# A change to a kernel

A Trainium2 kernel in Tile. Each change is traced through the code before it is run; then its result is given, and at the end why.

## The inputs

From the reference program:

~~~python
D_MODEL = 1024
BATCH = 1
SEQ = 256
DEPTH = 1
GRID_W = 64
CTX_LEN = 256
HEAD_DIM = 64
N_Q_HEADS = 8
N_KV_HEADS = 2
Q_GROUP = N_Q_HEADS // N_KV_HEADS
ATT_Q_W = N_Q_HEADS * HEAD_DIM
ATT_KV_W = N_KV_HEADS * HEAD_DIM
Q_BLOCK = 128
ROPE_THETA = 10000.0
ROPE_AXIS_DIM = HEAD_DIM // 2
HY_W = D_MODEL // 4
HY_ORDER = 2
HY_SHORT = 3
HY_BANDS = 16
HY_EMB = 2 * HY_BANDS + 1
HY_FFN = 64
HY_DECAY_TARGET = 1e-2
HY_DECAY_SHORT_PCT = 0.3
HY_DECAY_LONG_PCT = 1.5
FN_GROUPS = 4
FN_GROUP_W = D_MODEL // 16
FN_W = FN_GROUPS * FN_GROUP_W
MIX_W = ATT_Q_W + HY_W + FN_W
N_BRANCH = 3
OFF_Q = 0
OFF_K = OFF_Q + ATT_Q_W
OFF_V = OFF_K + ATT_KV_W
OFF_HY = OFF_V + ATT_KV_W
OFF_FN = OFF_HY + (HY_ORDER + 1) * HY_W
OFF_GATE = OFF_FN + FN_W
IN_W = OFF_GATE + N_BRANCH * D_MODEL
N_EXPERTS = 16
EXPERT_FF = 2 * D_MODEL
CAPACITY_FACTOR = 2
EPS = 1e-6
DEPTH_2 = 2
RWKV_WIDTH = D_MODEL // 4
RWKV_HEADS = RWKV_WIDTH // HEAD_DIM
RWKV_DECAY_LORA = 64
RWKV_ICLR_LORA = 64
MLA_V = 64
def setup_inputs(seed=0):
    out = dict(first_inputs(seed))
    for name, value in second_inputs(seed + 1).items():
        if name != "x":
            out[name + "_2"] = value
    return out
def setup_inputs(seed=0):
    import zlib
    import numpy as np
    out = dict(_drawn_inputs(seed))
    spreads = {}
    factors = {'ctx': 3.986,
     'norm1_g': 5.975,
     'norm2_g': 6.934,
     'q_gain': 8.0,
     'k_gain': 8.0,
     'hy_short_b': 7.852,
     'hy_f_b1': 6.227,
     'hy_f_b2': 5.088,
     'hy_f_freq': 8.0,
     'rwkv_w_up_2': 8.0,
     'rwkv_a_up_2': 3.103,
     'rwkv_k_k_2': 5.522,
     'rwkv_k_a_2': 5.595,
     'rwkv_ln_g_2': 8.0,
     'rwkv_ln_b_2': 8.0,
     'mla_q_norm_g_2': 8.0,
     'mla_kv_norm_g_2': 8.0,
     'ret_gn_g_2': 7.663}
    for name, (base, spread) in spreads.items():
        noise = np.random.default_rng([zlib.crc32(name.encode()), seed]).standard_normal(out[name].shape)
        drawn = base * np.exp(spread * noise) if base else spread * noise
        out[name] = jnp.asarray(drawn.astype(out[name].dtype))
    for name, factor in factors.items():
        out[name] = (out[name] * factor).astype(out[name].dtype)
    return out
~~~

## The kernel

This version passes the check below. Parts that the changes do not touch are left out, as marked.

~~~python
import math
from contextlib import ExitStack
import numpy as np
import concourse.bass as bass
import concourse.tile as tile
from concourse import mybir
from concourse._compat import with_exitstack
F32 = mybir.dt.float32
F32R = mybir.dt.float32r
I32 = mybir.dt.int32
AF = mybir.ActivationFunctionType
OP = mybir.AluOpType
AX = mybir.AxisListType
PSUM = bass.MemoryType.PSUM
# ... lines 15 to 47 left out
    same = i[:, None] // 16 == i[None, :] // 16
# ... lines 49 to 93 left out
    row = np.repeat(np.arange(4, dtype=f4), 64)
# ... lines 95 to 125 left out
        return self.pool.tile(shape, dt, tag=self.tag, name=name, bufs=self.bufs)
def _setup(ctx, tc, I):
    K = Ctx()
    nc = tc.nc
    K.tc, K.nc, K.I = tc, nc, I
    K.const = ctx.enter_context(tc.tile_pool(name="const", bufs=1))
    K.wp = ctx.enter_context(tc.tile_pool(name="w", bufs=3))
    K.keep = ctx.enter_context(tc.tile_pool(name="keep", bufs=1))
    K.cols = ctx.enter_context(tc.tile_pool(name="cols", bufs=1))
    K.ps = ctx.enter_context(tc.tile_pool(name="ps", bufs=1, space=PSUM))
    K.flip = 0
    cg = K.const.tile([128, _CG.shape[1]], F32, name="cg")
    nc.sync.dma_start(out=cg, in_=I["cg"])
    K.cg = cg
    K.cz = None
# ... lines 141 to 144 left out
    K.G = G
    K.ident = G("ident")
    K.eps = lambda i: cg[:, _OFFG["eps"][0] + i:_OFFG["eps"][0] + i + 1]
    def psum(shape, name="ps"):
        return K.ps.tile(shape, F32, tag="ps", name=name, bufs=2)
    K.psum = psum
    def psuma(shape, name="pa"):
        return K.ps.tile(shape, F32, tag="pa", name=name, bufs=2)
    K.psuma = psuma
    K.dense = 0
    def psumd(shape, name="pd", own=None):
        if own is None:
            own, K.dense = K.dense % 4 == 3, K.dense + 1
        return K.ps.tile(shape, F32, tag="pr" if own else "pd", name=name, bufs=1 if own else 3)
    K.psumd = psumd
    K.psumc = lambda shape, name="pc": psumd(shape, name, False)
    K.psumr = lambda shape, name="pr": psumd(shape, name, True)
    def mm(out, lhsT, rhs, start=True, stop=True, **kw):
        nc.tensor.matmul(out=out, lhsT=lhsT, rhs=rhs, start=start, stop=stop, **kw)
    K.mm = mm
# ... lines 165 to 168 left out
    K.mm3 = mm3
    def tr(out, in_, k=128):
        nc.tensor.transpose(out=out, in_=in_, identity=K.ident[0:k, 0:k])
    K.tr = tr
    K.rings = [(K.wp, 3)]
    K.turn = 0
# ... lines 175 to 184 left out
    K.wload = wload
# ... lines 186 to 191 left out
    K.split_w = split_w
# ... lines 193 to 195 left out
    K.split_to = split_to
    return K
def _ring(K, es, name, n):
    K.rings.append((es.enter_context(K.tc.tile_pool(name=name, bufs=n)), n))
    K.turn = 0
    es.callback(K.rings.pop)
def _sin(K, pool, out, ang, shape, cosine=False):
# ... lines 203 to 214 left out
def _gemv(K, pool, w, bcol, cs, who, out, plus=None, psum=None):
    nc = K.nc
    psum = psum or K.psum
    ps = psum([128, 512], "gemv")
# ... lines 219 to 239 left out
    K.nc.gpsimd.dma_start(out=t, in_=c.rearrange("(u n) -> u n", u=1).to_broadcast([128, 1024]))
    K.nc.scalar.activation(out=t, in_=t, func=AF.Silu)
    return t
def _gemv_by_vector(K, w, bcol, row, out, plus=False):
# ... lines 244 to 256 left out
    def __init__(self, K, tmp, x, zero=None, scale=None, psum=None):
        self.K, self.tmp, self.x, self.zero, self.scale, self.n = K, tmp, x, zero, scale, 0
        self.ps = (psum or K.psum)([128, 64], "stat")
    def add(self, kk):
        K = self.K
        q = self.tmp.tile([128, 256], F32, name="sqx")
        K.nc.scalar.activation(out=q, in_=self.x[:, kk, :], func=AF.Square, bias=0.0 if self.zero is None else self.zero,
                               scale=1.0 if self.scale is None else self.scale[:, kk:kk + 1])
# ... lines 265 to 269 left out
        K = self.K
        r = pool.tile([128, 64], F32, tag="rstd", name="rstd", bufs=1)
        K.nc.scalar.activation(out=r, in_=self.ps, func=AF.Sqrt, bias=K.eps(0))
        K.nc.vector.reciprocal(out=r, in_=r)
        return _spread(K, r)
    def by_token(self, pool):
        K = self.K
        m = pool.tile([128, 64], F32, name="mean")
        K.nc.scalar.activation(out=m, in_=self.ps, func=AF.Copy)
        ps = K.psum([128, 2], "means")
# ... lines 280 to 282 left out
        K.nc.scalar.activation(out=r, in_=ps, func=AF.Sqrt, bias=K.eps(0))
        K.nc.vector.reciprocal(out=r, in_=r)
        return r
def _spread(K, r):
    ps = K.psum([128, 256], "rstds")
    for g in range(4):
        K.mm(ps[:, 64 * g:64 * g + 64], K.G("s16")[:, 2 * g:2 * g + 1].to_broadcast([128, 128]), r, skip_group_check=True)
    return ps
def _stat(K, pool, x, tmp=None):
# ... lines 292 to 297 left out
    K.nc.scalar.activation(out=z, in_=after, func=AF.Sqrt, scale=0.0)
    return z
def _modulated(K, pool, x, r, sc, sh, hi, lo, ks):
    nc = K.nc
    for kk in ks:
        t = pool.tile([128, 256], F32, tag="mod", name="mod", bufs=4)
        nc.vector.scalar_tensor_tensor(out=t, in0=x[:, kk, :], scalar=sc[:, kk:kk + 1], in1=r, op0=OP.mult, op1=OP.mult)
        nc.scalar.activation(out=hi[:, kk, :], in_=t, func=AF.Identity, bias=sh[:, kk:kk + 1])
        nc.vector.scalar_tensor_tensor(out=lo[:, kk, :], in0=t, scalar=sh[:, kk:kk + 1], in1=hi[:, kk, :].bitcast(F32), op0=OP.add, op1=OP.subtract)
def _dense(K, w, order, hi, lo, each, cut=1024):
    po = [K.psumd([128, 2, 256], "do") for _ in range(4)]
# ... lines 309 to 323 left out
def _add_gated(K, x, g, stat=None):
# ... lines 325 to 332 left out
    if K.dbg and name in K.dbg:
        K.nc.sync.dma_start(out=K.dbg[name], in_=ap)
# ... lines 335 to 342 left out
        ps = K.psum([128, 2, 256], "bc")
# ... lines 344 to 350 left out
def _phase_a(K, x, cs2, md, colv, wr, es_b):
    nc, tc, I = K.nc, K.tc, K.I
    with ExitStack() as es8:
        K.sp = es8.enter_context(tc.tile_pool(name="split", bufs=3, side="right"))
        p8 = es8.enter_context(tc.tile_pool(name="p8", bufs=1, side="right"))
        b8 = lambda name, dt=F32, shape=(128, 8, 256): p8.tile(list(shape), dt, tag="b8", name=name, bufs=8)
        o_hi, o_lo = _mixer_parts(K, x, cs2, colv, md, wr, p8, b8)
        _ring(K, es_b, "w2", 10)
        return _project(K, x, o_hi, o_lo, md, wr, b8("sqr"))
def _mixer_parts(K, x, cs2, colv, md, wr, p8, b8):
    nc, tc, I, G = K.nc, K.tc, K.I, K.G
    with ExitStack() as es:
        pl = es.enter_context(tc.tile_pool(name="pl", bufs=1))
        _ring(K, es, "w1", 1)
        es_a = es.enter_context(ExitStack())
        pa = es_a.enter_context(tc.tile_pool(name="pa", bufs=1))
        b2 = lambda name, shape=(128, 2, 256): pa.tile(list(shape), F32, tag="b2", name=name, bufs=4)
        b4 = lambda name, shape: pl.tile(list(shape), F32, tag="b4", name=name, bufs=1)
        p4 = lambda name, shape: pl.tile(list(shape), F32, tag="p4", name=name, bufs=3)
# ... lines 370 to 385 left out
        xt = b8("xt", shape=(128, 2, 1024))
# ... lines 387 to 389 left out
        cx = b8("cx", shape=(128, 2, 1024))
# ... lines 391 to 414 left out
        nc.gpsimd.dma_start(out=hb, in_=I["hy_bias"][0].rearrange("(u o) c -> u (o c)", u=1).to_broadcast([128, 512]))
        gains = pa.tile([128, 2, 64], F32, name="gains")
        nc.gpsimd.dma_start(out=gains[:, 0, :], in_=I["q_gain"].to_broadcast([128, 64]))
        nc.gpsimd.dma_start(out=gains[:, 1, :], in_=I["k_gain"].to_broadcast([128, 64]))
# ... lines 419 to 421 left out
        rxc = p4("rxc", (128, 2, 256))
        rx, rc_ = rxc[:, 0, :], rxc[:, 1, :]
        xc = b8("xc")
        ps = K.psuma([64, 256], "hf1")
# ... lines 426 to 431 left out
        ps = K.psuma([64, 256], "hf2")
# ... lines 433 to 442 left out
        hw = b8("hw", shape=(128, 2, 1024))
        win = A("win", 2)
        for t in range(2):
            for d in range(2):
                ps = K.psuma([128, 2, 256], "hf3")
                K.mm(ps.rearrange("p a b -> p (a b)"), h2[:, t * 128:(t + 1) * 128], fw3[:, d * 512:(d + 1) * 512])
                nc.vector.tensor_tensor(out=hw[:, t, d * 512:(d + 1) * 512].rearrange("p (o c) -> p o c", o=2), in0=ps,
                                        in1=win[:, t:t + 1, :].to_broadcast([128, 2, 256]), op=OP.mult)
        nc.vector.memset(hw[0:1, 0, 512:1024], 0.0)
        ab = b8("ab", shape=(128, 2, 1024))
        nc.scalar.activation(out=ab, in_=hw, func=AF.Abs)
        _gemv(K, t2, wm[:, 0:1024], cv[:, 32:40], cs, 2, shc, psum=K.psumd)
        ps = K.psuma([128, 128], "hsum")
# ... lines 456 to 461 left out
        ps = K.psuma([128, 512], "hinv")
        for g in range(4):
            K.mm(ps[:, g * 128:(g + 1) * 128], G("s16")[:, 2 * g:2 * g + 1].to_broadcast([128, 128]), rq, skip_group_check=True)
        rn = b2("rn", (128, 512))
        nc.scalar.activation(out=rn, in_=ps, func=AF.Copy)
        pq = b8("pqf", shape=(128, 2, 2, 512))
# ... lines 468 to 474 left out
        for f in range(2):
            ps = K.psuma([128, 512], "S1p")
# ... lines 477 to 480 left out
            ps = K.psuma([128, 512], "S2p")
# ... lines 482 to 485 left out
        ps = K.psuma([128, 512], "S3p")
# ... lines 487 to 492 left out
        hh = b8("hh", F32R)
        hl = b8("hl", F32R)
        ch = b8("ch", F32R)
        cl = b8("cl", F32R)
        pq_ = [K.psumd([128, 512], "pq") for _ in range(2)]
        pkv = [K.psumd([128, 2, 256], "pkv") for _ in range(2)]
        for i in range(4):
# ... lines 500 to 502 left out
            for a in range(2):
                kk = 2 * i + a
                wh, wl = K.split_w(w[:, a, :], [128, 768])
                for t in range(2):
                    tk = slice(t * 128, (t + 1) * 128)
# ... lines 508 to 510 left out
                    l = (ch[:, kk, tk], cl[:, kk, tk])
                    K.mm3(pkv[t][:, 1, :], l, (wh[:, 512:768], wl[:, 512:768]), start=False, stop=(kk == 7), skip_group_check=True)
        nc.sync.dma_start(out=ca[:, na:], in_=I["ca"][:, na:])
        qk = b8("qk", shape=(128, 2, 12, 64))
        va = pl.tile([128, 4, 128], F32, name="va")
        for t in range(2):
            nc.scalar.activation(out=qk[:, t, 0:8, :].rearrange("p a b -> p (a b)"), in_=pq_[t], func=AF.Copy)
            nc.scalar.activation(out=qk[:, t, 8:10, :].rearrange("p a b -> p (a b)"), in_=pkv[t][:, 0, 0:128], func=AF.Copy)
            nc.scalar.activation(out=va[:, t, :], in_=pkv[t][:, 0, 128:256], func=AF.Copy)
            nc.scalar.activation(out=qk[:, t, 10:12, :].rearrange("p a b -> p (a b)"), in_=pkv[t][:, 1, 0:128], func=AF.Copy)
            nc.vector.tensor_copy(out=va[:, 2 + t, :], in_=pkv[t][:, 1, 128:256])
# ... lines 522 to 534 stand in the diff
                    pe = pl.tile([128, 512], F32, tag="pe", name="pe", bufs=2)
                    nc.scalar.activation(out=pe, in_=ps, func=AF.Exp, scale=0.125, bias=mx[:, 0:1], accum_out=mx[:, 1:2])
                    nc.vector.reciprocal(out=mx[:, 1:2], in_=mx[:, 1:2])
                    nc.scalar.activation(out=pe, in_=pe, func=AF.Copy, scale=mx[:, 1:2])
                    pt = K.psuma([128, 4, 128], "pt")
                    for j in range(4):
                        K.tr(pt[:, j, :], pe[:, j * 128:(j + 1) * 128])
                    nc.scalar.activation(out=pT[:, :, t * 128:(t + 1) * 128], in_=pt, func=AF.Copy)
            po = K.psuma([128, 256], "po")
            g = hp // 2
            for j in range(4):
                for i in range(2):
                    K.mm(po[64 * i:64 * i + 64, :], va[:, j, g * 64:(g + 1) * 64], pts[i][:, j, :], start=(j == 0), stop=(j == 3),
                         skip_group_check=True)
            K.split_to(o_hi[:, hp, :], o_lo[:, hp, :], po)
        def vec(i, to, plus=None, psum=None):
            _gemv(K, t2, wm[:, i * 1024:(i + 1) * 1024], cv[:, 32 + 8 * i:40 + 8 * i], cs, 1, md[:, to:to + 1, :], plus, psum)
        sq = b8("sq", shape=(128, 2, 12, 64))
        ss = pa.tile([128, 2, 12], F32, name="ssq")
        nc.scalar.activation(out=sq, in_=qk, func=AF.Square)
        nc.vector.tensor_reduce(out=ss, in_=sq, axis=AX.X, op=OP.add)
        nc.scalar.activation(out=ss, in_=ss, func=AF.Sqrt, scale=1.0 / 64, bias=K.eps(0))
# ... lines 557 to 565 stand in the diff
            nc.vector.tensor_tensor(out=q3, in0=q3, in1=ss[:, t, :].rearrange("p (h u) -> p h u", u=1).to_broadcast([128, 12, 64]), op=OP.mult)
            nc.vector.tensor_tensor(out=q3[:, 0:8, :], in0=q3[:, 0:8, :], in1=gains[:, 0:1, :].to_broadcast([128, 8, 64]), op=OP.mult)
            nc.vector.tensor_tensor(out=q3[:, 8:12, :], in0=q3[:, 8:12, :], in1=gains[:, 1:2, :].to_broadcast([128, 4, 64]), op=OP.mult)
            uv = q3[:, 0:10, :].rearrange("p h (i two) -> p h i two", two=2)
            u0, u1 = uv[:, :, :, 0], uv[:, :, :, 1]
            cb = rc[:, t:t + 1, :].to_broadcast([128, 10, 32])
            sb = rs[:, t:t + 1, :].to_broadcast([128, 10, 32])
            ro = p4("ro", (128, 10, 64))
            rv = ro.rearrange("p h (i two) -> p h i two", two=2)
            tm = pa.tile([128, 10, 32], F32, tag="rt", name="rt", bufs=1)
            nc.vector.tensor_tensor(out=rv[:, :, :, 0], in0=u0, in1=cb, op=OP.mult)
# ... lines 577 to 580 left out
            nc.vector.tensor_tensor(out=tm, in0=u1, in1=cb, op=OP.mult)
            nc.vector.tensor_tensor(out=rv[:, :, :, 1], in0=rv[:, :, :, 1], in1=tm, op=OP.add)
            for d in range(2):
                nc.vector.tensor_copy(out=kd[:, t, :, d, :], in_=ro[:, 8:10, :])
                nc.vector.tensor_copy(out=kd[:, 2 + t, :, d, :], in_=q3[:, 10:12, :])
            ps = K.psuma([128, 4, 128], "qTp")
            for j in range(4):
                K.tr(ps[:, j, :], ro[:, 2 * j:2 * j + 2, :].rearrange("p a b -> p (a b)"))
            nc.scalar.activation(out=qT[:, :, t * 128:(t + 1) * 128], in_=ps, func=AF.Copy)
        for g in range(2):
# ... lines 591 to 599 stand in the diff
            w = K.wload([128, 2, 768], win_[i * 256:(i + 1) * 256, 768:1536].rearrange("(a p) n -> p a n", p=128))
            for a in range(2):
                kk = 2 * i + a
                wh, wl = K.split_w(w[:, a, :], [128, 768])
                for n in range(6):
                    s = slice(n * 128, (n + 1) * 128)
                    K.mm3(phy[n // 2][:, n % 2, :], (wh[:, s], wl[:, s]), (hh[:, kk, :], hl[:, kk, :]),
                          start=(kk == 0 and n % 2 == 0), stop=(kk == 7), skip_group_check=True)
        pfn = K.psumd([128, 2, 256], "pfn")
        w = K.wload([128, 8, 256], win_[:, 1536:1792].rearrange("(a p) n -> p a n", p=128))
        for i in range(2):
            wh, wl = K.split_w(w[:, 4 * i:4 * i + 4, :], [128, 4, 256])
            for a in range(4):
                kk = 4 * i + a
                for t in range(2):
                    tk = slice(t * 128, (t + 1) * 128)
                    K.mm3(pfn[:, t, :], (hh[:, kk, tk], hl[:, kk, tk]), (wh[:, a, :], wl[:, a, :]),
                          start=(kk == 0 and t == 0), stop=(kk == 7), skip_group_check=True)
        hyT = b8("hyT", shape=(128, 6, 256))
# ... lines 619 to 633 left out
        vec(2, 3, None, K.psuma); nc.vector.tensor_scalar(out=md[:, 3, :], in0=md[:, 3, :], scalar1=0.5, scalar2=None, op0=OP.mult)
# ... lines 635 to 644 left out
        ps = K.psum([128, 2, 256], "fm2")
# ... lines 646 to 653 left out
        def conv_spec(src, o):
            pA = K.psum([128, 2, 256], "cA")
            pB = K.psum([128, 2, 256], "cB")
            for f in range(2):
                for t in range(2):
                    K.mm(pA[:, f, :], fwd[:, t, f * 128:(f + 1) * 128], src[:, t, :], start=(t == 0), stop=(t == 1), skip_group_check=True)
# ... lines 660 to 663 left out
            oc = slice(o * 256, (o + 1) * 256)
# ... lines 665 to 667 left out
            nc.vector.tensor_tensor(out=xa, in0=pA, in1=S1[:, :, oc], op=OP.mult)
            nc.vector.tensor_tensor(out=xb, in0=pA, in1=S2[:, :, oc], op=OP.mult)
# ... lines 670 to 677 left out
        ps = K.psum([128, 2, 256], "y1")
# ... lines 679 to 686 left out
        ps = K.psum([128, 2, 256], "y2")
# ... lines 688 to 697 left out
        def vec_steps(i, to, row):
            yield from _gemv_by_vector(K, I["w_mod_t"][i - 4], cv[:, 32 + 8 * i:40 + 8 * i], row, md[:, to:to + 1, :], i == 4)
            if i == 2:
                nc.vector.tensor_scalar(out=md[:, to, :], in0=md[:, to, :], scalar1=0.5, scalar2=None, op0=OP.mult)
            if i == 4:
                nc.vector.tensor_tensor(out=md[:, to, :], in0=md[:, to, :], in1=cw[:, 32:40], op=OP.mult)
        def asides():
            row = _silu_row(K, b4("crow", (128, 1024)), I["c"][0])
            for i, to in ((4, 1), (5, 2)):
                yield from vec_steps(i, to, row)
# ... lines 708 to 714 left out
        merged = _merge(K, hh, hl, o_hi, o_lo, b8, {2: lambda: (attend(3), roomier()), 1: lambda: None, 0: lambda: None}, aside)
        for _ in aside:
# ... lines 717 to 719 left out
def _merge(K, hh, hl, o_hi, o_lo, b8, after, aside):
    nc, I = K.nc, K.I
    win_ = I["w_in"][0]
    mT = b8("mT")
    def add(br, sg, j, py):
        js = slice(2 * j, 2 * j + 2)
# ... lines 726 to 732 left out
    for br, chunks in ((2, (6, 7)), (1, (4, 5)), (0, (0, 1, 2, 3))):
        pg = [K.psumd([128, 2, 256], "pg") for _ in range(4)]
        for i in range(4):
            w = K.wload([128, 2, 1024], win_[i * 256:(i + 1) * 256, 1792 + br * 1024:2816 + br * 1024].rearrange("(a p) n -> p a n", p=128))
            for a in range(2):
                kk = 2 * i + a
                wh, wl = K.split_w(w[:, a, :], [128, 1024])
                for _ in range(2):
                    next(aside, None)
                for n in range(8):
                    s = slice(n * 128, (n + 1) * 128)
# ... lines 744 to 746 left out
        sg = b8("sg")
        if br == 0:
            hi, lo = b8("m_hi", F32R), b8("m_lo", F32R)
        for j in range(4):
            nc.scalar.activation(out=sg[:, 2 * j:2 * j + 2, :], in_=pg[j], func=AF.Tanh, scale=0.5)
        py = [K.psumd([128, 2, 256], "py") for _ in range(4)]
        for i in range(len(chunks) // 2):
# ... lines 754 to 756 left out
            for step in ([(0, 1)] if last else [(0,), (1,)]):
                ws = [K.split_w(w[:, a, :], [128, 1024]) for a in step]
                for n in range(8):
                    s = slice(n * 128, (n + 1) * 128)
# ... lines 761 to 771 left out
class Router:
    def __init__(self, K, squares, x, wr, md, zero):
        nc = K.nc
        self.K, self.squares, self.x, self.wr, self.zero, self.n = K, squares, x, wr, zero, 0
        ps = K.psum([128, 16], "lgc")
        for kk in range(8):
            K.mm(ps, md[:, 0, kk:kk + 1].to_broadcast([128, 128]), wr[:, kk, :], start=(kk == 0), stop=(kk == 7))
        self.const = K.cols.tile([128, 16], F32, name="lgc")
        nc.vector.tensor_copy(out=self.const, in_=ps)
        nc.vector.tensor_tensor(out=wr, in0=wr, in1=md[:, 1, :].rearrange("p (k u) -> p k u", u=1).to_broadcast([128, 8, 16]), op=OP.mult)
        self.ps = K.psum([48, 256], "lg")
    def add(self, kk):
        K = self.K
        q = self.squares[:, kk, :]
        K.nc.scalar.activation(out=q, in_=self.x[:, kk, :], func=AF.Square, bias=self.zero)
# ... lines 787 to 790 left out
def _routing(K, pa, x, router, md, xg, half, ow):
    nc = K.nc
    both = pa.tile([48, 256], F32, name="lgs")
    nc.vector.tensor_copy(out=both, in_=router.ps)
    pts = {}
    for t in range(2):
        for j in range(2):
            pt = pts[t, j] = K.psumd([128, 4, 128], "xt")
# ... lines 799 to 821 left out
    ps = K.psum([16, 256], "affT")
# ... lines 823 to 826 left out
    for (t, j), pt in pts.items():
        js = slice(j * 512, (j + 1) * 512)
# ... lines 829 to 839 left out
    mk = wk
    nc.vector.tensor_scalar(out=mk, in0=wk, scalar1=0.0, scalar2=None, op0=OP.is_lt)
    po = pa.tile([16, 256], F32, name="pos")
    nc.vector.tensor_tensor_scan(out=po, data0=mk, data1=mk, initial=0.0, op0=OP.add, op1=OP.max)
    nc.vector.tensor_tensor(out=po, in0=po, in1=mk, op=OP.mult)
    ps = K.psum([128, 2, 16], "posT")
# ... lines 846 to 850 left out
    def gather(g, psum):
        es = slice(8 * g, 8 * g + 8)
        io = K.G("iota").rearrange("p (u s) -> p u s", u=1).to_broadcast([128, 8, 32])
        for t in range(2):
            nc.vector.tensor_tensor(out=oh[:, t, es], in0=io, op=OP.is_equal,
                                    in1=pt[:, t, es].rearrange("p (e u) -> p e u", u=1).to_broadcast([128, 8, 32]))
        for j in range(2):
            ps = [psum([128, 2, 256], "xg") for _ in range(2)]
# ... lines 859 to 878 left out
def _phase_b(K, x, md, fg, router, es_b):
    nc, tc, I = K.nc, K.tc, K.I
    with ExitStack() as es:
# ... lines 882 to 897 left out
        with tc.tile_pool(name="pr", bufs=1, side="right") as pr:
# ... lines 899 to 956 left out
        both = pool.tile([128, 64], F32, tag="rstd", name="both", bufs=1)
# ... lines 958 to 961 left out
        both = _spread(K, both)
# ... lines 963 to 980 left out
def _second_setup(K, pa, ss, cs2, invf):
    nc, I, pc = K.nc, K.I, K.cols
    S = Ctx()
    S.col, S.mod = [], []
    for l in range(2):
# ... lines 986 to 995 left out
        ps = K.psum([128, 128], "rows2T")
# ... lines 997 to 1006 left out
        S.mod.append(pc.tile([128, 9, 8], F32, name=f"mod{l}"))
# ... lines 1008 to 1022 left out
    _sin(K, ss, S.cos, ang, [128, 2, 48], cosine=True)
# ... lines 1024 to 1029 left out
    ps = K.psum([128, 2, 128], "rtabT")
# ... lines 1031 to 1049 left out
    def __init__(self, K, pc, x, r, scale, shift, rest=lambda: None):
        self.a = (K, Shared(pc, "t2", NC2), x, r, scale, shift)
        self.rest = rest
        self.hi = pc.tile([128, 8, 256], F32R, tag="b8", name="hh", bufs=2)
        self.lo = pc.tile([128, 8, 256], F32R, tag="b8", name="hl", bufs=2)
# ... lines 1055 to 1062 left out
        K.sp = es.enter_context(tc.tile_pool(name="split2", bufs=3))
# ... lines 1064 to 1066 left out
        row = _silu_row(K, pf.tile([128, 1024], F32, name="crow"), K.I["c_2"][0]) if vs else None
# ... lines 1068 to 1107 left out
        for _ in aside:
# ... lines 1109 to 1111 left out
        rings, K.rings = K.rings, K.rings[1:]
        h = after(st)
        K.rings = rings
# ... lines 1115 to 1132 left out
def _mix(K, pc, x, l, S, h, after):
    nc, tc, I = K.nc, K.tc, K.I
    w_in = I["w_in_2"][l]
    with ExitStack() as es:
        K.sp = es.enter_context(tc.tile_pool(name="split3", bufs=2))
        pm = es.enter_context(tc.tile_pool(name="pm0", bufs=1))
        P = Ctx()
        P.pool = pm
        tag = lambda pool, t, n: lambda name, shape=(128, 2, 256), dt=F32: pool.tile(list(shape), dt, tag=t, name=name, bufs=n)
        P.c2, P.c4, P.c8 = tag(pc, "t2", NC2), tag(pm, "c4", NC4), tag(pm, "c8", 3)
# ... lines 1143 to 1169 left out
        def shift(n0, nf, pz, zp):
            to = lambda n: zs[:, n, :] if n < 7 else zwa[:, n - 7, :]
# ... lines 1172 to 1244 left out
            R.oh = pc.tile([128, 8, 256], F32R, tag="b8", name="oh", bufs=2)
            R.ol = pc.tile([128, 8, 256], F32R, tag="b8", name="ol", bufs=2)
# ... lines 1247 to 1253 left out
def _retention(K, P, l, S, R):
# ... lines 1255 to 1265 left out
    qT = P.m2("rqT")
    kz = P.m4("rkz", (128, 2, 2, 256))
# ... lines 1268 to 1270 left out
        ps = K.psumr([128, 2, 256], "rT")
# ... lines 1272 to 1285 left out
    for hp in range(2):
        es_ = []
        for i in range(2):
            h = 2 * hp + i
# ... lines 1290 to 1295 left out
            for st in range(2):
                K.mm(ps[:, st, :], kz[:, hp, i, st * 128:(st + 1) * 128], qT[:, hp, :], skip_group_check=True)
            nc.vector.scalar_tensor_tensor(out=e, in0=ps, scalar=0.125, in1=e, op0=OP.mult, op1=OP.mult)
            es_.append(e)
            yield
        ps = K.psumr([128, 256], "rpy")
        for st in range(2):
            for i in range(2):
                h = 2 * hp + i
                K.mm(ps[64 * i:64 * i + 64, :], zv[:, st, h * 64:(h + 1) * 64], es_[i][:, st, :], start=(st == 0), stop=(st == 1), skip_group_check=True)
        nc.scalar.activation(out=y[:, hp, :], in_=ps, func=AF.Copy)
# ... lines 1307 to 1316 left out
    ps = psum([128, 512], "mean")
# ... lines 1318 to 1321 left out
    ps = _inverse_norm(K, alloc, K.G("bdm"), sq, psum, K.eps(eps_i))
    nc.vector.tensor_tensor(out=yf, in0=yf, in1=ps, op=OP.mult)
def _inverse_norm(K, alloc, sums, sq, psum, eps=None):
    nc = K.nc
    ps = psum([128, 128], "var")
# ... lines 1327 to 1335 left out
    ps = psum([128, 512], "ivb")
    for g in range(4):
        for h in range(2):
            K.mm(ps[64 * h:64 * h + 64, g * 128:(g + 1) * 128], K.G("s16")[:, 2 * g + h:2 * g + h + 1].to_broadcast([128, 64]), r, skip_group_check=True)
    return ps
def _latent(K, P, l, S, R):
    nc, I = K.nc, K.I
# ... lines 1343 to 1367 left out
    for ks in ((3, 4), (0, 1), (2,)):
        yield
        ps = K.psuma([128, 2, 256], "cT")
# ... lines 1371 to 1380 left out
    ps = K.psuma([128, 2, 128], "kpT")
# ... lines 1382 to 1387 left out
    sc = float(np.float32(96.0 ** -0.5))
    for g in range(2):
        kT = P.m4("kT", (128, 4, 256))
        nc.gpsimd.tensor_copy(out=kT[64:128], in_=kr[64:128].to_broadcast([64, 4, 256]))
        wt = K.wload([128, 2, 512], I["mla_w_ukv_2"][l][:, g * 512:(g + 1) * 512].rearrange("(a p) n -> p a n", p=128))
        ws = [K.split_w(wt[:, a, :], [128, 512]) for a in range(2)]
        pk = [K.psumc([128, 2, 256], "pk") for _ in range(2)]
        for a in range(2):
            for h in range(4):
                hs = slice(h * 128, h * 128 + 64)
# ... lines 1398 to 1403 left out
        for t in range(2):
            tk = slice(t * 128, (t + 1) * 128)
# ... lines 1406 to 1410 left out
        qT = P.m4("qT", (128, 4, 256))
        wt = K.wload([128, 3, 384], I["mla_w_uq_2"][l][:, g * 384:(g + 1) * 384].rearrange("(a p) n -> p a n", p=128))
        pq = [K.psumc([128, 2, 256], "pq") for _ in range(2)]
# ... lines 1414 to 1423 left out
        for j in range(2):
            js = slice(2 * j, 2 * j + 2)
            nc.scalar.activation(out=qT[0:64, js, :], in_=pq[j][0:64], func=AF.Copy)
            nc.vector.tensor_tensor(out=qT[64:128, js, :], in0=pq[j][64:128],
                                    in1=S.tab[64:128].rearrange("p (u t) -> p u t", u=1).to_broadcast([64, 2, 256]), op=OP.mult)
        for hp in range(2):
            yield
            pT = [P.m2(f"mpT{i}", (128, 2, 256)) for i in range(2)]
            for t in range(2):
                yield
                psc = K.psuma([128, 2, 256], "msc")
                for i in range(2):
                    K.mm(psc[:, i, :], qT[:, 2 * hp + i, t * 128:(t + 1) * 128], kT[:, 2 * hp + i, :], skip_group_check=True)
                mx = P.pool.tile([128, 4], F32, tag="mmx", name="mmx", bufs=3)
                nc.vector.tensor_reduce(out=mx[:, 0:2], in_=psc, axis=AX.X, op=OP.max)
                nc.vector.tensor_scalar(out=mx[:, 0:2], in0=mx[:, 0:2], scalar1=-sc, scalar2=None, op0=OP.mult)
                pe = P.m2("mpe")
                for i in range(2):
                    nc.scalar.activation(out=pe[:, i, :], in_=psc[:, i, :], func=AF.Exp, scale=sc, bias=mx[:, i:i + 1], accum_out=mx[:, 2 + i:3 + i])
# ... lines 1443 to 1445 left out
                pt = K.psuma([128, 4, 128], "mpt")
# ... lines 1447 to 1449 left out
                for i in range(2):
                    nc.scalar.activation(out=pT[i][:, :, t * 128:(t + 1) * 128], in_=pt[:, 2 * i:2 * i + 2, :], func=AF.Copy)
            yield
            po = K.psuma([128, 256], "mpo")
            for k in range(2):
                for i in range(2):
                    K.mm(po[64 * i:64 * i + 64, :], v[:, k, 4 * g + 2 * hp + i, :], pT[i][:, k, :], start=(k == 0), stop=(k == 1), skip_group_check=True)
            n = 2 + 2 * g + hp
# ... lines 1458 to 1463 left out
def _rwkv(K, P, l, S, zs, zwa, res):
    nc, I, G = K.nc, K.I, K.G
    col = S.col[l]
    V, SC, GP = nc.vector, nc.scalar, nc.gpsimd
    c2, c4, c8 = P.c2, P.c4, P.c8
    r, k, v = zs[:, 0:2, :], zs[:, 2:4, :], zs[:, 4:6, :]
    HF = (slice(0, 64), slice(64, 128))
    psd = (K.psum, K.psum)
    up = c2("up")
    for j, nm in enumerate(("rwkv_w_up_2", "rwkv_a_up_2")):
        GP.dma_start(out=up[:, j, :], in_=I[nm][l].rearrange("d r c -> (d r) c"))
    lz = c4("lz", (128, 2, 2, 256))
    GP.memset(lz, 0.0)
    for d in range(2):
        SC.activation(out=lz[HF[d], 0, d, :], in_=zwa[HF[d], 0, :], func=AF.Tanh)
        SC.activation(out=lz[HF[d], 1, d, :], in_=zwa[HF[d], 1, :], func=AF.Copy)
    gl = zs[:, 6, :]
    SC.activation(out=gl, in_=gl, func=AF.Tanh, scale=0.5)
    V.tensor_scalar(out=gl, in0=gl, scalar1=0.5, scalar2=0.5, op0=OP.mult, op1=OP.add)
    tw = c4("tw", (128, 2, 2, 256))
    ta = c4("ta", (128, 2, 2, 256))
    for j, dst, c0 in ((0, tw, 9), (1, ta, 13)):
        for d in range(2):
            ps = psd[d]([128, 2, 256], "wup")
            for ct in range(2):
                K.mm(ps[:, ct, :], up[:, j, ct * 128:(ct + 1) * 128], lz[:, j, d, :], skip_group_check=True)
            for ct in range(2):
                i = c0 + 2 * d + ct
                SC.activation(out=dst[:, d, ct, :], in_=ps[:, ct, :], func=AF.Tanh, scale=0.5, bias=col[:, i:i + 1])
# ... lines 1493 to 1495 left out
    for d in range(2):
        for sgn in (-1.0, 1.0):
            F = P.pool.tile([128, 8, 65], F32, tag="ff", name="ff", bufs=4)
            GP.memset(F[:, :, 0:1], 0.0)
            SC.activation(out=F[:, :, 1:65], in_=tw[:, d].rearrange("p c (n s) -> p (c n) s", s=64), func=AF.Exp, scale=sgn * 0.5 * EHALF,
                          bias=K.eps(3 if sgn < 0 else 5))
            V.tensor_tensor_scan(out=fl(F), data0=fl(F), data1=G("d1"), initial=0.0, op0=OP.mult, op1=OP.add)
            Fs.append(F)
        yield
    kk = c2("kk")
    for ct in range(2):
        SC.activation(out=kk[:, ct, :], in_=k[:, ct, :], func=AF.Copy, scale=col[:, 17 + ct:18 + ct])
    sq = c2("sq")
    SC.activation(out=sq, in_=kk, func=AF.Square)
    kkf = kk.rearrange("p a b -> p (a b)")
    ps = _inverse_norm(K, c2, G("bd1"), sq.rearrange("p a b -> p (a b)"), K.psum)
    V.tensor_tensor(out=kkf, in0=kkf, in1=ps, op=OP.mult)
    kkh = c2("kkh", (128, 512))
    SC.activation(out=kkh, in_=kkf, func=AF.Copy, scale=-0.5)
# ... lines 1515 to 1517 left out
    vz = c4("vz", (128, 4, 2, 128))
    GP.memset(vz[0:64, :, 0, :], 0.0)
    GP.memset(vz[64:128, :, 1, :], 0.0)
    ps = K.psum([128, 4, 128], "vt")
    for s in range(4):
        for par in range(2):
            K.mm(ps[HF[1 - par], s, :], v[:, s // 2, (2 * (s % 2) + par) * 64:(2 * (s % 2) + par + 1) * 64], K.ident, skip_group_check=True)
    for par in range(2):
        SC.activation(out=vz[HF[1 - par], :, par, :], in_=ps[HF[1 - par]], func=AF.Copy)
    D = [Ctx(), Ctx()]
    def prepare(d):
        o = D[d]
        F, Fi = Fs[2 * d], Fs[2 * d + 1]
        E, Fc, Fv = pr(F[:, :, 0:64]), pr(F[:, :, 1:65]), pr(Fi[:, :, 1:65])
        nka = c2("nka", (128, 512))
        V.scalar_tensor_tensor(out=nka, in0=ta[:, d].rearrange("p a b -> p (a b)"), scalar=1.0, in1=kkh, op0=OP.add, op1=OP.mult)
        km = c2("km")
        for ct in range(2):
            SC.activation(out=km[:, ct, :], in_=ta[:, d, ct, :], func=AF.Identity, scale=col[:, 114 + ct:115 + ct], bias=col[:, 116 + ct:117 + ct])
        V.tensor_tensor(out=km, in0=km, in1=k, op=OP.mult)
        o.KR = c4("KR", (128, 2, 4, 2, 64))
        V.tensor_tensor(out=o.KR[:, 0], in0=ch(kk), in1=(E if d == 0 else Fv), op=OP.mult)
        V.tensor_tensor(out=o.KR[:, 1], in0=ch(r), in1=(Fc if d == 0 else Fv), op=OP.mult)
        o.KB = c4("KB", (128, 4, 2, 2, 64))
        nk4 = nka.rearrange("p (s par t) -> p s par t", par=2, t=64)
        for par in range(2):
# ... lines 1544 to 1589 stand in the diff
                for par in range(2):
                    K.tr(ps[:, s, par, :], o.KB[:, 2 * j + s, par].rearrange("p a t -> p (a t)"))
            for hf in range(2):
                SC.activation(out=o.KA[:, hf, 2 * j:2 * j + 2, :, 64:128], in_=ps[:, :, :, 64 * hf:64 * hf + 64], func=AF.Copy)
        yield
        o.X = c4("X", (128, 2, 4, 128))
        ps = psd[d]([128, 4, 128], "pX")
        for s in range(4):
            K.tr(ps[:, s, :], o.KR[:, 0, s].rearrange("p par t -> p (par t)"))
        for hf in range(2):
            SC.activation(out=o.X[:, hf, :, 64:128], in_=ps[:, :, 64 * hf:64 * hf + 64], func=AF.Copy)
        ps = psd[d]([128, 2, 4, 64], "AV")
        for par in range(2):
            for hf in range(2):
                for s in range(4):
                    K.mm(ps[HF[par], hf, s, :], o.AK[:, hf, s, par, :], vz[:, s, par, 64 * hf:64 * hf + 64], skip_group_check=True)
        SC.activation(out=o.X[:, :, :, 0:64], in_=ps, func=AF.Copy)
    i2 = lambda name, shape, n=1: P.pool.tile(list(shape), F32, tag=name, name=name, bufs=n)
    def invert(d):
        o = D[d]
        C = i2("iC", (128, 16, 8))
        V.tensor_reduce(out=C.rearrange("p c s -> p s c"), in_=o.Lm.rearrange("p s (b c) -> p s c b", b=4), axis=AX.X, op=OP.add)
        Nt = c2("iN", (128, 16, 2, 16))
        V.transpose(out=Nt.rearrange("p c b r -> p (c b r)"), in_=C.rearrange("p c (s u) -> p c s u", u=1).to_broadcast([128, 16, 8, 4]))
# ... lines 1614 to 1616 left out
        V.tensor_scalar(out=Ns, in0=Nt[:, :, 0, :], scalar1=sel[:, 0:1], scalar2=None, op0=OP.mult)
        V.scalar_tensor_tensor(out=Ns, in0=Nt[:, :, 1, :], scalar=sel[:, 1:2], in1=Ns, op0=OP.mult, op1=OP.add)
        o.Ns = Ns
        o.T = P.pool.tile([128, 8, 16], F32, tag="iT", name="iT", bufs=2)
        V.tensor_copy(out=o.T, in_=G("tid").rearrange("p (a b) -> p a b", a=8))
    def eliminate(d, i):
# ... lines 1623 to 1625 left out
        V.tensor_tensor(out=tm[:, :, 0:n], in0=o.Ns[:, lo:lo + n, j:j + 1].rearrange("p c u -> p u c").to_broadcast([128, 8, n]),
                        in1=o.T[:, :, j:j + 1].to_broadcast([128, 8, n]), op=OP.mult)
        V.tensor_tensor(out=o.T[:, :, lo:lo + n], in0=o.T[:, :, lo:lo + n], in1=tm[:, :, 0:n], op=OP.subtract)
    def place(d):
# ... lines 1630 to 1632 left out
        for b in range(2):
            V.tensor_scalar(out=W[:, :, b, :], in0=o.T, scalar1=sel[:, b:b + 1], scalar2=None, op0=OP.mult)
        Wt = i2("iX", (128, 8, 8, 2, 2))
        V.transpose(out=Wt.rearrange("p r s b x -> p (r s b x)"), in_=W.rearrange("p r b c -> p (r b c)"))
        Tc = i2("iY", (128, 8, 2, 8))
        tv = Tc.rearrange("p s x r -> p r s x")
        for x_ in range(2):
            V.tensor_tensor(out=tv[:, :, :, x_], in0=Wt[:, :, :, 0, x_], in1=Wt[:, :, :, 1, x_], op=OP.add)
        o.TT = c4("TT", (128, 8, 2, 64))
        tc_ = Tc.rearrange("p s x r -> p s (x r)").rearrange("p s (u c) -> p s u c", u=1)
        for par in range(2):
            pmv = G("pm").rearrange("p (par b) -> p par b", par=2)[:, par].rearrange("p (u b w) -> p u b w", u=1, w=1)
            V.tensor_tensor(out=o.TT[:, :, par, :].rearrange("p s (b c) -> p s b c", b=4), in0=tc_.to_broadcast([128, 8, 4, 16]),
                            in1=pmv.to_broadcast([128, 8, 4, 16]), op=OP.mult)
    def solve(d):
        o = D[d]
        o.MT = c4("MT", (128, 8, 2, 64))
        ps = psd[d]([128, 8, 64], "pM")
        for par in range(2):
            GP.memset(o.MT[HF[1 - par], :, par, :], 0.0)
            for hs in range(8):
                K.mm(ps[HF[par], hs, :], o.E[:, hs, :], o.TT[:, hs, par, :], skip_group_check=True)
        for par in range(2):
            SC.activation(out=o.MT[HF[par], :, par, :], in_=ps[HF[par]], func=AF.Copy)
        yield
        Xf = o.X.rearrange("p h s c -> p (h s) c")
        def apply(lhs, rhs, hf, name):
            ps = psd[d]([128, 4, 128], name)
            for s in range(4):
                for par in range(2):
                    K.mm(ps[HF[par], s, :], lhs[:, 4 * hf + s, par, :], rhs[:, 4 * hf + s, :], skip_group_check=True)
            return ps
        Y0 = c4("Y0", (128, 8, 128))
        for hf in range(2):
            ps = apply(o.TT, Xf, hf, "pY0")
            SC.activation(out=Y0[:, 4 * hf:4 * hf + 4, :], in_=ps, func=AF.Copy)
        yield
        Z = Y0
        for i in range(2):
            Zn = c4(f"Z{i}", (128, 8, 128))
            for hf in range(2):
                hs = slice(4 * hf, 4 * hf + 4)
                ps = apply(o.MT, Z, hf, "pZ")
                V.tensor_tensor(out=Zn[:, hs, :], in0=ps, in1=Y0[:, hs, :], op=OP.add)
# ... lines 1677 to 1679 left out
        for par in range(2):
            Pk = HF[1 - par]
            GP.memset(o.VX[Pk, :, :, par, 64:128], 0.0)
            for hf in range(2):
                SC.activation(out=o.VX[Pk, hf, :, par, 0:64], in_=vz[Pk, :, par, 64 * hf:64 * hf + 64], func=AF.Copy)
        for hf in range(2):
            ps = apply(o.MT, Z, hf, "pZ")
            for par in range(2):
                V.tensor_tensor(out=o.VX[HF[par], hf, :, par, :], in0=ps[HF[par]], in1=Y0[HF[par], 4 * hf:4 * hf + 4, :], op=OP.add)
    yps = []
    def states(d):
# ... lines 1691 to 1696 left out
        for ct in range(2):
            ps = psd[d]([128, 3, 128], "pG")
            for c in range(3):
                s, par = slot(ct, c0 + c)
                for hf in range(2):
                    K.mm(ps[HF[hf], c, :], o.VX[:, hf, s, par, 64:128], o.KA[:, hf, s, par, :], skip_group_check=True)
            kr = o.KR[:, 1, 2 * ct:2 * ct + 2].rearrange("p s par t -> p (s par) t")
            V.tensor_tensor(out=o.RS[:, ct], in0=ps[:, :, 0:64], in1=kr[:, c0:c0 + 3, :], op=OP.add)
            V.tensor_tensor(out=o.HT[:, ct], in0=ps[:, :, 64:128], in1=ib.to_broadcast([128, 3, 64]), op=OP.add)
        yield
        o.Z = c2("Zs", (128, 2, 3, 64))
        ps = psd[d]([128, 2, 3, 64], "pS")
        for hf in range(2):
            for ct in range(2):
                for c in range(3):
                    s, par = slot(ct, d + c)
                    K.mm(ps[HF[hf], ct, c, :], o.KA[:, hf, s, par, 64:128], o.VX[:, hf, s, par, 0:64], skip_group_check=True)
        V.tensor_tensor(out=o.Z.rearrange("p c n s -> p (c n) s") if False else o.Z, in0=ps,
                        in1=o.FC[:, :, 0:3].rearrange("p c (n u) -> p c n u", u=1).to_broadcast([128, 2, 3, 64]), op=OP.mult)
        yield
        o.ST = c2("ST", (128, 3, 2, 64))
        for st in range(3):
            src = st if d == 0 else 3 - st
            if st == 0:
                V.tensor_copy(out=o.ST[:, 0], in_=o.Z[:, :, src - d, :])
                continue
            ps = psd[d]([128, 2, 64], "pC")
            for ct in range(2):
                for hf in range(2):
                    K.mm(ps[HF[hf], ct, :], o.HT[HF[hf], ct, src - c0, :], o.ST[HF[hf], st - 1, ct, :], skip_group_check=True)
            for ct in range(2):
                V.scalar_tensor_tensor(out=o.ST[:, st, ct, :], in0=ps[:, ct, :], scalar=o.FC[:, ct, src - d:src - d + 1], in1=o.Z[:, ct, src - d, :],
                                       op0=OP.mult, op1=OP.add)
        yield
        ps = psd[d]([128, 8, 64], "pY1")
        for hf in range(2):
            for ct in range(2):
                for c in range(4):
                    s, par = slot(ct, c)
                    K.mm(ps[HF[hf], 4 * ct + c, :], o.VX[:, hf, s, par, 0:64], o.KA[:, hf, s, par, 0:64], skip_group_check=True)
        yps.append(ps)
    def carried(d):
        o = D[d]
        c0 = 1 - d
        ps = psd[d]([128, 2, 3, 64], "pY2")
        for ct in range(2):
            for c in range(3):
                st = c if d == 0 else 2 - c
                for hf in range(2):
                    K.mm(ps[HF[hf], ct, c, :], o.ST[HF[hf], st, ct, :], o.RS[HF[hf], ct, c, :], skip_group_check=True)
        V.tensor_tensor(out=y4[:, :, c0:c0 + 3, :], in0=y4[:, :, c0:c0 + 3, :], in1=ps, op=OP.add)
# ... lines 1748 to 1762 left out
    for d in range(2):
# ... lines 1764 to 1770 left out
        if d == 0:
            SC.activation(out=yf, in_=p2, func=AF.Copy)
        else:
            V.tensor_tensor(out=yf, in0=yf, in1=p2, op=OP.add)
# ... lines 1775 to 1777 left out
    GP.dma_start(out=gup, in_=I["rwkv_g_up_2"][l])
    _head_norm(K, c2, y, 1, K.psum)
    rk = c2("rk")
    for ct in range(2):
        SC.activation(out=y[:, ct, :], in_=y[:, ct, :], func=AF.Identity, scale=col[:, 23 + ct:24 + ct], bias=col[:, 25 + ct:26 + ct])
        V.scalar_tensor_tensor(out=rk[:, ct, :], in0=r[:, ct, :], scalar=col[:, 21 + ct:22 + ct], in1=k[:, ct, :], op0=OP.mult, op1=OP.mult)
    ps = K.psum([128, 2, 256], "bonus")
    K.mm(ps.rearrange("p a b -> p (a b)"), G("bd1"), rk.rearrange("p a b -> p (a b)"))
    V.tensor_tensor(out=rk, in0=ps, in1=v, op=OP.mult)
    V.tensor_tensor(out=y, in0=y, in1=rk, op=OP.add)
    ps = K.psum([128, 2, 256], "pg")
    for ct in range(2):
        K.mm(ps[:, ct, :], gup[:, ct * 128:(ct + 1) * 128], gl, skip_group_check=True)
    V.tensor_tensor(out=y, in0=y, in1=ps, op=OP.mult)
    res.y = y
def _second_block(K, x, out, first):
    nc, tc, I, S = K.nc, K.tc, K.I, K.S
    with ExitStack() as es:
        pc = es.enter_context(tc.tile_pool(name="pc", bufs=1))
        t2 = Shared(pc, "t2", NC2)
        n = _OFFZ["r1"][0]
        K.cz = pc.tile([128, n], F32, name="cz")
        nc.gpsimd.dma_start(out=K.cz, in_=I["cz"][:, 0:n])
        def then(l, i, *vs):
            def f(st):
                _dump(K, f"x{'cab'[i // 3]}{l - (i == 0)}", x)
                h = Normed(K, pc, x, st.done(pc), S.mod[l][:, i + 1, :], S.mod[l][:, i, :])
                for v in vs:
                    S.vec(t2, *v, K.psuma)
# ... lines 1807 to 1823 left out
        pts = [[K.psumd([128, 4, 128], "oT") for _ in range(2)] for _ in range(2)]
        for kk in range(8):
            g = t2.tile([128, 256], F32, name="xg")
            nc.vector.tensor_scalar(out=g, in0=x[:, kk, :], scalar1=S.final_g[:, kk:kk + 1], scalar2=None, op0=OP.mult)
            for t in range(2):
                K.tr(pts[kk // 4][t][:, kk % 4, :], g[:, t * 128:(t + 1) * 128])
        r = st.by_token(po)
        for j in range(2):
            for t in range(2):
                js = slice(j * 512, (j + 1) * 512)
                pf = pts[j][t].rearrange("p a b -> p (a b)")
# ... lines 1835 to 1841 left out
    I = dict(zip(_INS + ["w_mod_t", "w_ada_t", "cg", "ca", "cz"], args[:-1]))
# ... lines 1843 to 1859 left out
def kernel(**inputs):
# ... lines 1861 to 1869 left out
    for name, a in data.items():
        arrays[f"in_{name}_dram"] = a
        args.append(nc.dram_tensor(f"in_{name}_dram", a.shape, mybir.dt.from_np(a.dtype), kind="ExternalInput").ap())
    for i, (shape, dtype) in enumerate(_OUTS):
        dt = mybir.dt.from_np(np.dtype(dtype))
        args.append(nc.dram_tensor(f"out_{i}_dram", shape, dt, kind="ExternalOutput").ap())
# ... lines 1876 to 1879 left out
~~~

## The check

Each version is built for the chip and then run in the instruction-level simulator with its race detector on. The run must end, and the outputs must be finite and agree with the reference within bounds. A version can fail by a data race, a semaphore race, a deadlock, NaN or inf, wrong values, a read of memory that it has not written, or a refusal by the build. The simulator fills memory that was never written with NaN and refuses most reads of bytes that still belong to an earlier tile. Tile gives a tile its slot at its first write; tiles of one tag take their slots in the order in which the code first writes them, while other ready work may be reordered; a deadlock over slots is found when the kernel is built.

## Change 1, to the kernel above

~~~diff
--- before.py
+++ after.py
@@ -522,13 +522,14 @@
         o_hi = b8("o_hi", F32R)
         o_lo = b8("o_lo", F32R)
         def attend(hp):
-            pts = []
-            for i in range(2):
-                pT = p4("pT", (128, 4, 256))
-                pts.append(pT)
-                for t in range(2):
-                    ps = K.psuma([128, 512], "sc")
-                    K.mm(ps, qT[:, hp, t * 128:(t + 1) * 128], kz[:, hp // 2, i, :])
+            pts = [p4("pT", (128, 4, 256)) for _ in range(2)]
+            for t in range(2):
+                scs = [K.psuma([128, 512], "sc") for _ in range(2)]
+                for i in range(2):
+                    hf = slice(64 * i, 64 * i + 64)
+                    K.mm(scs[i], qT[hf, hp, t * 128:(t + 1) * 128], kz[hf, hp // 2, :])
+                for i in range(2):
+                    ps, pT = scs[i], pts[i]
                     mx = pl.tile([128, 2], F32, tag="mx", name="mx", bufs=4)
                     nc.vector.tensor_reduce(out=mx[:, 0:1], in_=ps, axis=AX.X, op=OP.max)
                     nc.vector.tensor_scalar(out=mx[:, 0:1], in0=mx[:, 0:1], scalar1=-0.125, scalar2=None, op0=OP.mult)
@@ -557,9 +558,7 @@
         nc.vector.reciprocal(out=ss, in_=ss)
         qT = pl.tile([128, 4, 256], F32, name="qT")
         kd = p4("kd", (128, 4, 2, 2, 64))
-        kz = b8("kz", shape=(128, 2, 2, 512))
-        nc.gpsimd.memset(kz[64:128, :, 0, :], 0.0)
-        nc.gpsimd.memset(kz[0:64, :, 1, :], 0.0)
+        kz = b8("kz", shape=(128, 2, 512))
         rc, rs = A("rc", 2), A("rs", 2)
         for t in range(2):
             q3 = qk[:, t, :, :]
@@ -591,9 +590,7 @@
             ps = K.psuma([128, 4, 128], "kTp")
             for j in range(4):
                 K.tr(ps[:, j, :], kd[:, j, g, :, :].rearrange("p a b -> p (a b)"))
-            for i in range(2):
-                hf = slice(64 * i, 64 * i + 64)
-                nc.scalar.activation(out=kz[hf, g, i, :], in_=ps[hf].rearrange("p a b -> p (a b)"), func=AF.Copy)
+            nc.scalar.activation(out=kz[:, g, :], in_=ps.rearrange("p a b -> p (a b)"), func=AF.Copy)
         K.S = _second_setup(K, pa, t2, cs2, A("invf"))
         phy = [K.psumd([128, 2, 256], "phy") for _ in range(3)]
         for i in range(4):
@@ -1544,46 +1541,41 @@
             V.tensor_tensor(out=o.KB[:, :, par, 1 - par, :], in0=ch(km)[:, :, par, :], in1=(Fv if d == 0 else E)[:, :, par, :], op=OP.mult)
             V.tensor_tensor(out=o.KB[:, :, par, par, :], in0=nk4[:, :, par, :], in1=(Fv if d == 0 else E)[:, :, par, :], op=OP.mult)
         yield
-        o.KZ = []
-        for hf in range(2):
-            z = c4("KZ", (128, 2, 4, 2, 64))
-            GP.memset(z[HF[1 - hf]], 0.0)
-            SC.activation(out=z[HF[hf]], in_=o.KR[HF[hf]], func=AF.Copy)
-            o.KZ.append(z)
         o.FC = P.pool.tile([128, 2, 4], F32, name=f"FC{d}")
         V.tensor_copy(out=o.FC.rearrange("p c (n u) -> p (c n) u", u=1), in_=F[:, :, 64:65])
     def products(d):
         o = D[d]
-        ps = psd[d]([128, 8, 64], "pN")
-        for par in range(2):
-            for hf in range(2):
-                for s in range(4):
-                    K.mm(ps[HF[par], 4 * hf + s, :], o.KZ[hf][:, 0, s, par, :], o.KB[:, s, par, par, :], skip_group_check=True)
+        pss = [psd[d]([128, 4, 64], "pN") for _ in range(2)]
+        for s in range(4):
+            for par, hf in ((0, 0), (1, 1), (1, 0), (0, 1)):
+                K.mm(pss[hf][HF[par], s, :], o.KR[HF[hf], 0, s, par, :], o.KB[HF[hf], s, par, par, :], skip_group_check=True)
         yield
         mk = G("mkn").rearrange("p (d m j) -> p d m j", d=2, m=2)
         Lm = c2("Lm", (128, 8, 64))
-        V.tensor_tensor(out=Lm, in0=ps, in1=mk[:, d, 0:1, :].to_broadcast([128, 8, 64]), op=OP.mult)
         o.E = c2("E", (128, 8, 64))
-        V.tensor_tensor(out=o.E, in0=ps, in1=mk[:, d, 1:2, :].to_broadcast([128, 8, 64]), op=OP.mult)
+        for m, to in ((0, Lm), (1, o.E)):
+            for hf in range(2):
+                V.tensor_tensor(out=to[:, 4 * hf:4 * hf + 4, :], in0=pss[hf], in1=mk[:, d, m:m + 1, :].to_broadcast([128, 4, 64]), op=OP.mult)
         o.Lm = Lm
         o.KA = c8("KA", (128, 2, 4, 2, 128))
         o.AK = c4("AK", (128, 2, 4, 2, 64))
         yield
         m1 = G("mk1").rearrange("p (d a t) -> p d a t", d=2, a=2)
-        for hf in range(2):
-            for j in range(2):
-                ps = psd[d]([128, 2, 2, 2, 64], "pA")
-                for s in range(2):
-                    for par in range(2):
-                        K.mm(ps[:, s, par], o.KB[:, 2 * j + s, par].rearrange("p a t -> p (a t)"), o.KZ[hf][:, :, 2 * j + s, par, :],
+        for j in range(2):
+            pss = [psd[d]([128, 2, 2, 2, 64], "pA") for _ in range(2)]
+            for s in range(2):
+                for par in range(2):
+                    for hf in range(2):
+                        K.mm(pss[hf][:, s, par], o.KB[HF[hf], 2 * j + s, par].rearrange("p a t -> p (a t)"), o.KR[HF[hf], :, 2 * j + s, par, :],
                              start=True, stop=True, skip_group_check=True)
-                p4 = ps.rearrange("p s par a t -> p (s par) a t")
+            for hf in range(2):
+                p4 = pss[hf].rearrange("p s par a t -> p (s par) a t")
                 js = slice(4 * j, 4 * j + 4)
                 V.tensor_tensor(out=o.AK[:, hf].rearrange("p s par t -> p (s par) t")[:, js, :], in0=p4[:, :, 0, :],
                                 in1=m1[:, d, 0:1, :].to_broadcast([128, 4, 64]), op=OP.mult)
                 V.tensor_tensor(out=o.KA[:, hf].rearrange("p s par t -> p (s par) t")[:, js, 0:64], in0=p4[:, :, 1, :],
                                 in1=m1[:, d, 1:2, :].to_broadcast([128, 4, 64]), op=OP.mult)
-                yield
+            yield
         for j in range(2):
             ps = psd[d]([128, 2, 2, 128], "pT")
             for s in range(2):
~~~

### Trace

1. The hunks in order.
- `attend`: loop becomes t outside, i inside; two "sc" tiles of tag "pa" (bufs=2) are written before either is read; score matmuls use K=64 on `qT[hf]`, `kz[hf]`; both `pT` (tag "p4", bufs=3) are first written during t=0.
- `kz` shrinks to (128, 2, 512), tag "b8"; two GpSimd memsets go.
- `kz[:, g, :]` is filled by one copy over 128 partitions.
- `prepare`: two `KZ` tiles (tag "c4") go.
- `products`, pN: two [128, 4, 64] tiles of tag "ps" (bufs=2) replace one [128, 8, 64]; operands are `KR[HF[hf]]`, `KB[HF[hf]]`.
- `Lm` and `o.E` are written in halves from `pss[hf]`.
- pA: two "ps" tiles per j; the yield falls once per j.

2. Slots of tag "pa" in `attend`. `psuma` is `K.ps.tile(shape, F32, tag="pa", name=name, bufs=2)`, so "sc", "pt" and "po" share two slots, A and B. A [128, 512] fp32 tile is 2048 bytes per partition, one bank. First-write order for one call: sc0, sc1, pt(i=0), pt(i=1) for t=0, the same four for t=1, then po.

3. Trip t=0. sc0 takes A and sc1 takes B. Can pt(i=0) get a slot? It needs one release. The readers of sc0 are `tensor_reduce(out=mx[:, 0:1], in_=ps, ...)` and `activation(out=pe, in_=ps, func=AF.Exp, ...)`. These need an `mx` slot (bufs=4) and a `pe` slot (bufs=2), neither of which depends on pt. After the Exp, A is free and pt(0) takes it. For i=1: the Exp on sc1 needs the second `pe` slot, which is free. B is released and pt(1) takes it. No cycle on this trip.

4. Trip t=1. sc0' needs A, released by `activation(out=pT[:, :, 0:128], in_=pt, func=AF.Copy)` for i=0. That copy is the first write of `pts[0]` and needs a "p4" slot. sc1' needs B, released by the copy into `pts[1]`, which needs a second "p4" slot. `pe` for t=1, i=0 needs the slot of the first `pe`, released once its four `K.tr` have read it. Those transposes precede sc0' in code. po comes last and for its slot waits for the copy out of pt(0) of t=1.

5. Does the earlier first write of `pts[1]` starve tag "p4"? Before: pts[0] first written at (i=0, t=0), pts[1] at (i=1, t=0), with pts[0] live until the po matmuls. So two `pT` were live together already. Now pts[1] is first written two sub-steps sooner, inside the same call, and no other "p4" tile is written in between. The first-write order pts[0], pts[1] is the same and the peak is two of three slots. The other "p4" tiles are `rxc`, `kd`, `ro`; the readers of `kd` and `ro` are the transposes before `attend`. The calls of attend(0..2) are left out.

6. Values of the scores. `kd[:, t, :, d, :]` holds the keys for d=0 and d=1, so `kd[:, j, g, :, :]` is 128 columns with head g twice. After `K.tr`, partitions 0:64 and 64:128 of `ps` both hold the transposed key. `qT[:, j, ...]` holds heads 2j (partitions 0:64) and 2j+1 (64:128). Before: contraction over 128 partitions with the other half of `kz` zero, giving the sum over half i. Now: `qT[hf, hp, ...]` [64, 128] against `kz[hf, hp // 2, :]` [64, 512], the sum over the same 64 partitions. For hp=3, i=1: head 7 against g=1 on partitions 64:128, as before. Output is [128, 512].

7. Is `kz` written before it is read? The copy `out=kz[:, g, :]` for g=0, 1 covers 128 partitions by 1024 columns, the whole tile. Its source `ps` [128, 4, 128] is fully written by four transposes. The removed memsets leave no unwritten byte. 4 KiB per partition fits under the 8 KiB of "b8", and Tile takes the slot at the first copy.

8. Row tiles and banks in `attend`. The Trainium skill, "PSUM — Partial Sum Buffer", warns that two TensorE writes from different row tiles of one tiling mode into one bank and quadrant collide when nothing orders them. Here row tile 0 writes scs[0] and row tile 64 writes scs[1]; both are live, so they lie in different banks. Does pt(0) follow into A safely? It waits on the release of sc0, behind the Exp. Both operands of each matmul start at the same partition, 0 or 64, which the Trainium skill, "TensorE: Matmul & The Clock Gate", lists as legal tile positions.

9. pN values. `KZ[hf]` was `KR` on `HF[hf]` and zero elsewhere, so the old product summed over `HF[hf]` only. New: lhsT `KR[HF[hf], 0, s, par, :]` [64, 64], rhs `KB[HF[hf], s, par, par, :]` [64, 64], out `pss[hf][HF[par], s, :]`. Old column block 4*hf+s maps to `pss[hf][:, s]`. For s=0: (0,0) fills pss[0][0:64], (1,1) pss[1][64:128], (1,0) pss[0][64:128], (0,1) pss[1][0:64]. Through s=3 both tiles are full. Each tile is written from one row tile only. Every matmul has `start=True, stop=True`; clearing the bits leaves the data, and nothing accumulates.

10. `Lm` and `o.E`: `to[:, 4*hf:4*hf+4, :]` from `pss[hf]` with mask m=0 for `Lm`, m=1 for `E`, both halves covered. One PSUM input and one SBUF input each, a legal VectorE pair.

11. The suspicion: both "ps" slots are now held across the first `yield` in `products`, where one was held before. If the driver interleaves products(0) and products(1), does it lock? Written order: pN(0)a, pN(0)b, pN(1)a, pN(1)b, then the vector reads of d=0. pN(1)a needs a slot; release comes from the reads of pN(0), which depend on the d=0 matmuls and on "t2" slots for `Lm` and `E`. Those reads are ready work and may be ordered ahead of the stalled matmuls of d=1, so the first-write order is met. A cycle would need `Lm(0)` to wait behind a "t2" tile that depends on a later "ps" tile; the old interleave also held two slots at that point, one per d. The driver lines 1748 to 1762 and NC2 are left out.

12. pA. lhsT `KB[HF[hf], 2j+s, par]` [64, 128], rhs `KR[HF[hf], :, 2j+s, par, :]` [64, 2, 64], the same free pattern that `KZ` had, out [128, 2, 64]. Each tile is 512 fp32, one bank, filled by four matmuls of row tile hf. j=0 fills `AK`/`KA` rows 0:4 for both hf, j=1 rows 4:8. Both tiles are read before the `yield`, so none is held across it. First writes of `AK` and `KA` keep their order.

13. Removals. Tag "c4" loses two tiles per d, which lowers pressure; `KR` was already read later by "pX" and `states`, so its life is unchanged. The yields in `products` drop by two; the loop that consumes them is left out, and data order is tracked per tile. No printed line uses `KZ` or four-index `kz` again.

14. Weighing. No fault follows from the printed lines. The riskiest new access is the pair of K=64 matmuls from rows 0 and 64 issued back to back, closed by `pss = [psd[d](...) for _ in range(2)]` and `scs = [...]`, one bank per row tile. The remaining possible fault is a slot deadlock on "ps" across the yield of step 11, resting on unseen lines. The forecast is a pass.

Verdict before the run: it passes the check (chance of passing: 77 in 100).

### Result

The version passed the check. It also gave the right result on a Trainium2 chip.

## Why change 1 passed

A near version failed with a data race:

~~~text
PsumBankConflict: PSUM bank conflict (core 0): PE WRITE(pN_9332) and the earlier PE WRITE(pN_9332) both use PSUM bank 0, partitions 0-31, and nothing orders them: the earlier instruction is PE instruction #5678 and engine PE is only synchronized with PE instructions through #5656. PSUM collision: two Tensor Engine matmuls from different row tiles (stationary operands at SBUF partitions 0 and 64, tiling mode 64x64) write the same PSUM bank quadrant (partitions 0-63 and 0-63) without ordering. The PE array runs different row tiles of one tiling mode concurrently; on trn2 this is NRT error 1004 (PSUM_COLLISION) at 4 or more fp32 columns per matmul and silently wrong sums at 1-2 columns.
[cut]
~~~

From that version to this one:

~~~diff
--- before.py
+++ after.py
@@ -1546,14 +1546,15 @@
     def products(d):
         o = D[d]
-        ps = psd[d]([128, 8, 64], "pN")
+        pss = [psd[d]([128, 4, 64], "pN") for _ in range(2)]
         for s in range(4):
-            for par, hf in ((0, 0), (1, 1), (0, 1), (1, 0)):
-                K.mm(ps[HF[par], 4 * hf + s, :], o.KR[HF[hf], 0, s, par, :], o.KB[HF[hf], s, par, par, :], skip_group_check=True)
+            for par, hf in ((0, 0), (1, 1), (1, 0), (0, 1)):
+                K.mm(pss[hf][HF[par], s, :], o.KR[HF[hf], 0, s, par, :], o.KB[HF[hf], s, par, par, :], skip_group_check=True)
         yield
         mk = G("mkn").rearrange("p (d m j) -> p d m j", d=2, m=2)
         Lm = c2("Lm", (128, 8, 64))
-        V.tensor_tensor(out=Lm, in0=ps, in1=mk[:, d, 0:1, :].to_broadcast([128, 8, 64]), op=OP.mult)
         o.E = c2("E", (128, 8, 64))
-        V.tensor_tensor(out=o.E, in0=ps, in1=mk[:, d, 1:2, :].to_broadcast([128, 8, 64]), op=OP.mult)
+        for m, to in ((0, Lm), (1, o.E)):
+            for hf in range(2):
+                V.tensor_tensor(out=to[:, 4 * hf:4 * hf + 4, :], in0=pss[hf], in1=mk[:, d, m:m + 1, :].to_broadcast([128, 4, 64]), op=OP.mult)
         o.Lm = Lm
         o.KA = c8("KA", (128, 2, 4, 2, 128))
~~~

The riskiest place is "pN" in `products`. With `KZ` gone, the matmuls are 64×64 tiles whose stationary operand `o.KR[HF[hf], 0, s, par, :]` starts at partition 0 or 64. The deciding rule is in the Trainium skill, "PSUM — Partial Sum Buffer": two TensorE writes from different row tiles of one tiling mode into one bank and quadrant, with nothing ordering them, collide. The message states the same rule.

The near version kept one `ps = psd[d]([128, 8, 64], "pN")`, 512 fp32, one bank. For each s, (0, 0) and (0, 1) both wrote partitions 0:64, from rows 0 and 64, in column blocks s and 4+s. That is likely the pair in "partitions 0-63 and 0-63".

`pss = [psd[d]([128, 4, 64], "pN") for _ in range(2)]`, indexed `pss[hf]`, gives each row tile its own live tile and so its own bank. `scs[i]` and the "pA" tiles follow the same scheme.

The original kernel also used one "pN" tile; there the zero-padded `o.KZ[hf]` spanned 128 partitions, so all matmuls shared one row tile. The chip run gave the right result.

The trace in hindsight. Steps 8, 9 and 14 decided it: one PSUM tile per row tile. Step 5 is false in "now pts[1] is first written two sub-steps sooner": of the four (i, t) sub-steps, its first write moved from the third to the second, one sooner; the finding on "p4" stands. Step 5 also names only the transposes as readers of `kd` and `ro`, but `nc.vector.tensor_copy(out=kd[:, t, :, d, :], in_=ro[:, 8:10, :])` reads `ro` too; it also stands before `attend`. Step 13's "No printed line uses `KZ` or four-index `kz` again" is false as written: `_retention` reads `kz[:, hp, i, st * 128:(st + 1) * 128]`, though that `kz` is its own tile "rkz", which the change does not touch. Steps 5, 11 and 13 rested on left-out lines: the calls of `attend`, the driver of `products`, and NC2. Step 11's "the old interleave also held two slots" was a guess about that driver. The pass settles the doubt of steps 11 and 14: no slot deadlock on "ps", "pa" or "p4" was found at build.

To carry over. When zero-padded 128-partition matmul operands are replaced by 64-partition slices starting at 0 and 64, list each matmul's row tile, PSUM tile and output partitions, and check that no bank and quadrant is written from both row tiles without an ordering; different columns do not separate them.
